# A change to a kernel

A Trainium2 kernel in Tile for eight cores. Each change is traced through the code before it is run; then its result is given, and at the end why.

## The inputs

From the reference program:

~~~python
D_MODEL = 2048
BATCH = 1
SEQ = 256
DEPTH = 1
ATTN_HEADS = 16
ATTN_HEAD_DIM = 128
ATTN_W = ATTN_HEADS * ATTN_HEAD_DIM
SSM_HEADS = 32
SSM_HEAD_DIM = 64
SSM_W = SSM_HEADS * SSM_HEAD_DIM
MIX_W = ATTN_W + SSM_W
SSM_GROUPS = 8
SSM_HEADS_PER_GROUP = SSM_HEADS // SSM_GROUPS
SSM_STATE = 128
CONV_WIDTH = 5
CONV_DIM = SSM_W + 2 * SSM_GROUPS * SSM_STATE
CHUNK = 128
IN_W = 3 * ATTN_W + SSM_W + CONV_DIM + 2 * SSM_HEADS
DILATED_PATTERNS = ((128, 1), (512, 4), (2048, 16))
BLK = 64
NUM_BUCKETS = 32
MAX_DISTANCE = 1024
NEG_INF = -1e30
D_FF = 4 * D_MODEL
EPS = 1e-6
kernel_name = "hybrid_dilated_attn_ssd_block"
_drawn_inputs = setup_float32
def setup_float32(seed: int = 0) -> dict:
    key = jax.random.key(0)
    ks = jax.random.split(key, 20)
    f32 = jnp.float32
    nrm = lambda k, shape, s: jax.random.normal(k, shape, f32) * s
    dt0 = jnp.exp(jax.random.uniform(ks[8], (DEPTH, 2, SSM_HEADS), f32,
                                     math.log(1e-3), math.log(1e-1)))
    return {
        "x": nrm(ks[0], (BATCH, SEQ, D_MODEL), 1.0),
        "norm_mix_g": 1.0 + nrm(ks[1], (DEPTH, D_MODEL), 0.02),
        "w_in": nrm(ks[2], (DEPTH, D_MODEL, IN_W), D_MODEL ** -0.5),
        "q_norm_g": 1.0 + nrm(ks[3], (DEPTH, ATTN_HEAD_DIM), 0.02),
        "k_norm_g": 1.0 + nrm(ks[4], (DEPTH, ATTN_HEAD_DIM), 0.02),
        "rel_bias": nrm(ks[5], (NUM_BUCKETS, ATTN_HEADS), 0.5),
        "conv_w": nrm(ks[6], (DEPTH, CONV_WIDTH, CONV_DIM), CONV_WIDTH ** -0.5),
        "conv_b": nrm(ks[7], (DEPTH, CONV_DIM), 0.01),
        "dt_bias": dt0 + jnp.log(-jnp.expm1(-dt0)),
        "a_log": jnp.log(jax.random.uniform(ks[9], (DEPTH, 2, SSM_HEADS), f32, 1.0, 16.0)),
        "d_skip": 1.0 + nrm(ks[10], (DEPTH, SSM_HEADS), 0.1),
        "ssd_norm_g": 1.0 + nrm(ks[11], (DEPTH, SSM_W), 0.02),
        "w_out": nrm(ks[12], (DEPTH, MIX_W, D_MODEL), MIX_W ** -0.5),
        "norm_mlp_g": 1.0 + nrm(ks[13], (DEPTH, D_MODEL), 0.02),
        "w_up": nrm(ks[14], (DEPTH, D_MODEL, D_FF), D_MODEL ** -0.5),
        "w_down": nrm(ks[15], (DEPTH, D_FF, D_MODEL), D_FF ** -0.5),
    }
def setup_float32(seed=0):
    import zlib
    import numpy as np
    out = dict(_drawn_inputs(seed))
    spreads = {}
    factors = {'norm_mix_g': 2.921,
     'q_norm_g': 8.0,
     'k_norm_g': 8.0,
     'conv_b': 5.512,
     'ssd_norm_g': 4.533,
     'norm_mlp_g': 3.404}
    for name, (base, spread) in spreads.items():
        noise = np.random.default_rng([zlib.crc32(name.encode()), seed]).standard_normal(out[name].shape)
        drawn = base * np.exp(spread * noise) if base else spread * noise
        out[name] = __import__('jax').numpy.asarray(drawn.astype(out[name].dtype))
    for name, factor in factors.items():
        out[name] = (out[name] * factor).astype(out[name].dtype)
    return out
def setup_inputs():
    return {k: jnp.asarray(v).astype(jnp.bfloat16) for k, v in setup_float32(0).items()}
~~~

## The kernel

This version passes the check below.

~~~python
import math
import numpy as np
import ml_dtypes
import concourse.bass as bass
import concourse.tile as tile
from concourse.masks import make_identity
from concourse import mybir
BF = mybir.dt.bfloat16
F32 = mybir.dt.float32
AL = mybir.AluOpType
AF = mybir.ActivationFunctionType
AX = mybir.AxisListType
FR = mybir.dt.float32r
F16 = mybir.dt.float16
EPS = 1e-6
GROUPS = [list(range(8))]
def input_shard_spec():
    c = ("core_a", "core_b", "hbm")
    return {
        "rel_bias": (None, c),
        "dt_bias": (None, None, c),
        "a_log": (None, None, c),
        "d_skip": (None, c),
        "ssd_norm_g": (None, c),
        "norm_mlp_g": (None, c),
        "w_out": (None, None, c),
        "w_up": (None, None, c),
        "w_down": (None, None, c),
    }
def _consts():
    d = np.arange(512) - 255
    nb, max_exact = 16, 8
    n = np.abs(d)
    nf = np.maximum(n, 1).astype(np.float32)
    large = max_exact + (np.log(nf / np.float32(max_exact)) / np.float32(math.log(1024 / max_exact))
                         * np.float32(nb - max_exact)).astype(np.int32)
    large = np.minimum(large, nb - 1)
    bucket = (d > 0) * nb + np.where(n < max_exact, n, large)
    onehot = (np.arange(32)[:, None] == bucket[None, :]).astype(np.float32)
    mult = (n <= 64).astype(np.int64) + (d % 4 == 0) + (d % 16 == 0)
    logc = np.where(mult > 0, np.log(np.maximum(mult, 1)), -1e30).astype(np.float32)
    hi = logc.astype(ml_dtypes.bfloat16).astype(np.float32)
    lo_ = np.where(mult > 0, logc - hi, 0.0)
    onehot = np.concatenate([onehot, hi[None], lo_[None]]).astype(ml_dtypes.bfloat16)
    return onehot
def kernel(tc, ins, outs):
    nc = tc.nc
    onehot_np = _consts()
    onehot_d = nc.inline_tensor(onehot_np, name="conehot")
    x, w_in = ins["x"], ins["w_in"]
    out = outs[0]
    with (
        tc.sbuf_pool(name="sb", bufs=1) as sb,
        tc.psum_pool(name="ps", bufs=8) as pp,
        tc.tile_pool(name="dr", bufs=1, space=bass.MemoryType.DRAM) as dr,
        tc.manual_schedule(engines={mybir.EngineType.PE}),
    ):
        def ps(name, dt=F32):
            return pp.tile([128, 512] if dt == F32 else [128, 1024], dt, name=name, tag="ps")
        def rsqrt(o, i, bias=0.0):
            nc.scalar.activation(o, i, AF.Ln, bias=bias)
            return nc.scalar.activation(o, o, AF.Exp, scale=-0.5)
        def dep(cls, inst, deps):
            for d in deps:
                tc.add_manual_dep(inst.ins, d.ins.name,
                                  mybir.DependencyInfo(cls, mybir.DependencyReason.DATA), reason="order")
            return inst
        def after(inst, *deps):
            return dep(mybir.DependencyClass.Sync, inst, deps)
        def behind(inst, *deps):
            return dep(mybir.DependencyClass.NoSync, inst, deps)
        nc.scalar.preload_act_table_set("natural_log_exp_and_others")
        eps = sb.tile([128, 1], F32, name="eps")
        nc.vector.memset(eps[:], EPS)
        warm = sb.tile([128, 128], BF, name="warm", tag="ysq")
        nc.vector.memset(warm[:], 0.0)
        xt = sb.tile([128, 2, 2048], BF, name="xt", tag="xt")
        def xload(q, g):
            q.dma_start(out=xt[:, :, g * 512:(g + 1) * 512],
                        in_=x[0, :, g * 512:(g + 1) * 512].rearrange("(t p) c -> p t c", p=128))
        xload(nc.sync, 0)
        grow = sb.tile([16, 128], BF, name="grow")
        nc.scalar.dma_start(out=grow[:], in_=ins["norm_mix_g"][0, :].rearrange("(r c) -> r c", c=128))
        xload(nc.scalar, 1)
        identt = sb.tile([128, 128], BF, name="identt")
        make_identity(nc, identt[:])
        ident = identt[:]
        revt = sb.tile([128, 128], BF, name="revt")
        rev = revt[:]
        relb = sb.tile([34, 2], BF, name="relb")
        nc.vector.memset(relb[32:34, :], 1.0)
        nc.scalar.dma_start(out=relb[0:32, :], in_=ins["rel_bias"][:, :])
        onehot = sb.tile([34, 512], BF, name="onehot", tag="oh")
        nc.scalar.dma_start(out=onehot[:], in_=onehot_d[:, :])
        pid = nc.sync.partition_id()
        pidg = nc.gpsimd.partition_id()
        wqk = sb.tile([128, 2, 16, 256], BF, name="wqk", tag="wqk")
        wq, wk = wqk[:, 0], wqk[:, 1]
        wct = sb.tile([128, 16, 512], BF, name="wc", tag="wc")
        wc = wct[:]
        wB = sb.tile([128, 2, 16, 256], BF, name="wB", tag="wB")
        wv, wz = wB[:, 0], wB[:, 1]
        wdt = sb.tile([128, 16, 64], BF, name="wdt")
        def wload(dst, start, n, i, kk=8):
            nc.sync.dma_start(
                out=dst[:, i * kk:(i + 1) * kk, :],
                in_=w_in[0, i * kk * 128:(i + 1) * kk * 128, bass.ds(start, n)].rearrange("(k p) c -> p k c", p=128))
        Q0, K0 = pid * 256, pid * 256 + 2048
        wload(wq, Q0, 256, 0, 4)
        wload(wk, K0, 256, 0, 4)
        wload(wq, Q0, 256, 1, 4)
        xload(nc.sync, 2)
        wload(wk, K0, 256, 1, 4)
        xload(nc.sync, 3)
        wload(wq, Q0, 256, 2, 4)
        wload(wq, Q0, 256, 3, 4)
        wload(wk, K0, 256, 1)
        for i in range(2):
            wload(wc[:, :, 0:256], pid * 256 + 8192, 256, i)
        nc.sync.dma_start(out=wdt[:, :, 0:36],
                          in_=w_in[0, :, bass.ds(pid * 4 + 12288, 36)].rearrange("(k p) c -> p k c", p=128))
        for i in range(2):
            wload(wc[:, :, 256:384], pid * 128 + 10240, 128, i)
        for i in range(2):
            wload(wc[:, :, 384:512], pid * 128 + 11264, 128, i)
        crow = sb.tile([24, 128], BF, name="crow")
        for c in range(4):
            off = [0, 128, 2048, 3072][c]
            step = 256 if c < 2 else 128
            nc.gpsimd.dma_start(out=crow[c * 5:5 + c * 5, :],
                                in_=ins["conv_w"][0, :, bass.ds(pidg * step + off, 128)])
        cb_w = ins["conv_b"]
        nc.gpsimd.dma_start(out=crow[20:22, :], in_=cb_w[0, bass.ds(pidg * 256, 256)].rearrange("(r c) -> r c", c=128))
        nc.gpsimd.dma_start(out=crow[22:23, :], in_=cb_w[0:1, bass.ds(pidg * 128 + 2048, 128)])
        nc.gpsimd.dma_start(out=crow[23:24, :], in_=cb_w[0:1, bass.ds(pidg * 128 + 3072, 128)])
        dtb = sb.tile([128, 8], BF, name="dtb")
        nc.gpsimd.dma_start(out=dtb[:], in_=ins["dt_bias"][0:1].rearrange("o d h -> o (d h)").to_broadcast([128, 8]))
        alog = sb.tile([128, 8], BF, name="alog")
        nc.gpsimd.dma_start(out=alog[:], in_=ins["a_log"][0:1].rearrange("o d h -> o (d h)").to_broadcast([128, 8]))
        prow = sb.tile([6, 128], BF, name="prow")
        nc.gpsimd.dma_start(out=prow[4:5, :], in_=ins["q_norm_g"][:, :])
        nc.gpsimd.dma_start(out=prow[5:6, :], in_=ins["k_norm_g"][:, :])
        cst = sb.tile([128, 384], BF, name="cst")
        U, ones, L_ = [cst[:, i * 128:(i + 1) * 128] for i in range(3)]
        nc.gpsimd.memset(cst[:], 1.0)
        nc.gpsimd.memset(rev, 0.0)
        for o, cm, base, op, fill, st in ((U, -1, 0, AL.is_ge, 0.0, 1), (L_, 1, 0, AL.is_ge, 0.0, -1), (rev, 1, -127, AL.not_equal, 1.0, 1)):
            nc.gpsimd.affine_select(out=o, in_=o, compare_op=op, fill=fill, base=base, pattern=[[st, 128]], channel_multiplier=cm)
        o256 = sb.tile([128, 128], BF, name="o256")
        nc.vector.memset(o256[:], 1.0 / 256.0)
        onesr = sb.tile([128, 128], FR, name="onesr")
        nc.gpsimd.tensor_scalar(onesr[:], o256[:], 256.0, None, AL.mult)
        xp = sb.tile([128, 4, 260], BF, name="xp")
        nc.vector.memset(xp[:, :, 0:2], 0.0)
        nc.vector.memset(xp[:, :, 258:260], 0.0)
        wm_ps = ps("wm_ps")
        for i in range(6):
            nc.tensor.matmul(wm_ps[:], lhsT=warm[:], rhs=warm[:, 0:1].to_broadcast([128, 512]), start=True, stop=True)
        gT = sb.tile([128, 16], F32, name="gT")
        def gtr():
            gT_ps = ps("gT_ps", BF)
            nc.tensor.transpose(gT_ps[:, 0:16], grow[:], ident[0:16, 0:16])
            nc.vector.tensor_copy(gT[:], gT_ps[:, 0:16])
        hT = sb.tile([128, 16, 256], BF, name="hT")
        ha = hv = None
        def xtr(kg):
            nonlocal ha, hv
            if kg == 0:
                gtr()
            tp = [ps(f"xT{kg}{e}", BF) for e in range(2)]
            for j in range(4):
                k = kg * 4 + j
                for t in range(2):
                    o = (j // 2) * 256 + t * 128
                    nc.tensor.transpose(tp[j % 2][:, o:o + 128], xt[:, t, k * 128:(k + 1) * 128], ident)
            for j in range(4):
                k = kg * 4 + j
                src = tp[j % 2][:, (j // 2) * 256:(j // 2) * 256 + 256]
                if j % 2 == 0:
                    hv = nc.vector.tensor_scalar(hT[:, k, :], src, gT[:, k:k + 1], None, AL.mult)
                else:
                    ha = nc.scalar.activation(hT[:, k, :], src, AF.Copy, scale=gT[:, k:k + 1])
        q_ps, k_ps = ps("q_ps"), ps("k_ps")
        def qkproj(o, w, k0, n=4):
            for k in range(k0, k0 + n):
                for t in range(2):
                    nc.tensor.matmul(o[:, t * 256:(t + 1) * 256], lhsT=hT[:, k, t * 128:(t + 1) * 128], rhs=w[:, k, :],
                                     start=(k == 0 and t == 0), stop=(k == 15 and t == 1))
        xtr(0)
        for i in range(2):
            nc.tensor.matmul(wm_ps[:, 0:256], lhsT=warm[:], rhs=warm[:, 0:1].to_broadcast([128, 256]), start=True, stop=True)
        qkproj(q_ps, wq, 0)
        xtr(1)
        qkproj(k_ps, wk, 0)
        qkproj(q_ps, wq, 4)
        xtr(2)
        qkproj(k_ps, wk, 4)
        xtr(3)
        rb_ps = ps("rb_ps")
        nc.tensor.matmul(rb_ps[0:2, :], lhsT=relb[:], rhs=onehot[:], start=True, stop=True)
        rbt = sb.tile([2, 2, 512], BF, name="rbt", tag="zt")
        cT_ps = ps("cT_ps", BF)
        nc.tensor.transpose(cT_ps[:, 0:24], crow[:], ident[0:24, 0:24])
        cT = sb.tile([128, 24], F32, name="cT")
        qkproj(q_ps, wq, 8, 8)
        revs = sb.tile([128, 64], BF, name="revs")
        for i in range(2):
            pr = slice(i * 64, i * 64 + 64)
            nc.gpsimd.tensor_copy(revs[pr, :], rev[pr, 64 - i * 64:128 - i * 64])
        identf = sb.tile([128, 128], F16, name="identf")
        nc.gpsimd.tensor_copy(identf[:], ident)
        nc.sync.dma_start(out=prow[0:2, :], in_=ins["norm_mlp_g"][0, :].rearrange("(r c) -> r c", c=128))
        nc.sync.dma_start(out=prow[2:4, :], in_=ins["ssd_norm_g"][0, :].rearrange("(r c) -> r c", c=128))
        dsk = sb.tile([128, 4], BF, name="dsk")
        nc.sync.dma_start(out=dsk[:], in_=ins["d_skip"][0:1, :].to_broadcast([128, 4]))
        for i in range(2):
            wload(wz, pid * 256 + 6144, 256, i)
        for i in range(2):
            wload(wv, pid * 256 + 4096, 256, i)
        wo = sb.tile([128, 32, 256], BF, name="wo")
        for i in (2, 3, 0, 1):
            nc.sync.dma_start(out=wo[:, i * 8:(i + 1) * 8, :],
                              in_=ins["w_out"][0, i * 1024:(i + 1) * 1024, :].rearrange("(k p) c -> p k c", p=128))
        wu0 = sb.tile([128, 8, 1024], BF, name="wu0")
        wuc = [wu0]
        wus = ins["w_up"][0].rearrange("(r c p) n -> c p r n", c=2, p=128)
        def load_up(c, i, n=2, o=0):
            return nc.sync.dma_start(out=wuc[c][:, i * 2 + o:i * 2 + o + n, :], in_=wus[c, :, i * 2 + o:i * 2 + o + n, :])
        uplate = [lambda: load_up(0, 3), lambda: load_up(1, 0, 1), lambda: load_up(1, 0, 1, 1)] + [lambda i=i: load_up(1, i) for i in range(1, 4)]
        junk = sb.tile([128, 2, 2048], BF, name="junk", tag="M")
        ssx = sb.tile([128, 2], F32, name="ssx")
        behind(nc.scalar.activation(junk[:, 0], xt[:, 0, :], AF.Square, accum_out=ssx[:, 0:1]), ha)
        behind(nc.vector.scalar_tensor_tensor(junk[:, 1], xt[:, 1, :], 1.0, xt[:, 1, :], AL.mult, AL.mult, accum_out=ssx[:, 1:2]), hv)
        ms1 = sb.tile([128, 2], F32, name="ms1")
        nc.vector.tensor_scalar(ms1[:], ssx[:], 1.0 / 2048.0, EPS, AL.mult, AL.add)
        s1 = sb.tile([128, 2], F32, name="s1")
        rsqrt(s1[:], ms1[:])
        em1 = sb.tile([128, 2], F32, name="em1")
        nc.vector.tensor_scalar(em1[:], ms1[:], EPS, None, AL.mult)
        dg = sb.tile([128, 2, 128], FR, name="dg")
        for t in range(2):
            dgl = nc.vector.tensor_scalar(dg[:, t, :], ident, s1[:, t:t + 1], None, AL.mult)
        nc.scalar.activation(rbt[:, 0, :], rb_ps[0:2, :], AF.Copy)
        behind(nc.vector.tensor_scalar(cT[:], cT_ps[:, 0:24], 0.5, None, AL.mult), dgl)
        nc.vector.tensor_tensor(rbt[:, 1, :], rb_ps[0:2, :], rbt[:, 0, :], AL.subtract)
        diagw = sb.tile([128, 6, 128], BF, name="diagw")
        for j in range(6):
            q = 15 + j if j < 5 else 23
            nc.gpsimd.tensor_scalar(diagw[:, j, :], ident, cT[:, q:q + 1], None, AL.mult)
        xown = sb.tile([128, 2, 256], BF, name="xown")
        nc.gpsimd.tensor_copy(xown[:], xt[:, :, bass.ds(pidg * 256, 256)])
        rbd = dr.tile([2, 2, 512], BF, name="rbd")
        nc.gpsimd.dma_start(out=rbd[:].rearrange("l h n -> h l n"), in_=rbt[:])
        R = sb.tile([128, 960], BF, name="R", tag="R")
        src = rbd[:]
        win = bass.AP(tensor=src.tensor, offset=src.offset, ap=[[1024, 2], [1, 64], [1, 960]])
        Abc = sb.tile([128, 8], F32, name="Abc")
        behind(nc.scalar.activation(Abc[:], alog[:], AF.Exp), ha)
        behind(nc.vector.tensor_scalar(Abc[:], Abc[:], -1.0, None, AL.mult), hv)
        qkproj(k_ps, wk, 8, 8)
        dt_ps = ps("dt_ps")
        s1bc_ps = ps("s1bc_ps")
        nc.tensor.matmul(s1bc_ps[:, 0:256], lhsT=onesr[:], rhs=dg[:].rearrange("p a b -> p (a b)"), start=True, stop=True)
        s1bc = sb.tile([128, 256], F32, name="s1bc")
        nc.vector.tensor_copy(s1bc[:], s1bc_ps[:, 0:256])
        qn = sb.tile([128, 2, 4, 128], F16, name="qn", tag="wu1")
        sq = sb.tile([128, 2, 4, 128], BF, name="sq", tag="t4")
        ssq = sb.tile([128, 2, 4], F32, name="ssq")
        rs = sb.tile([128, 2, 4], F32, name="rs")
        for t in range(2):
            for i in range(2):
                o = t * 256 + i * 128
                nc.scalar.activation(sq[:, t, i, :], q_ps[:, o:o + 128], AF.Square, accum_out=ssq[:, t, i:i + 1])
                nc.scalar.activation(sq[:, t, 2 + i, :], k_ps[:, o:o + 128], AF.Square, accum_out=ssq[:, t, 2 + i:3 + i])
        nc.vector.scalar_tensor_tensor(rs[:], ssq[:], 1.0 / 128.0, em1[:].unsqueeze(2).to_broadcast([128, 2, 4]), AL.mult, AL.add)
        ri = rsqrt(rs[:].rearrange("p a b -> p (a b)"), rs[:].rearrange("p a b -> p (a b)"))
        pT = sb.tile([128, 6], F32, name="pT")
        MLPG, SSDG = 0, 2
        qg = sb.tile([128, 1], F32, name="qg")
        xc = sb.tile([128, 4, 256], BF, name="xc")
        def proj(pj, c, k0=0, k1=16):
            cc = 0
            for k in range(k0, k1):
                nc.tensor.matmul(pj[:, cc * 256:(cc + 1) * 256], lhsT=wc[:, k, c * 128:(c + 1) * 128], rhs=hT[:, k, :],
                                 start=(k == 0), stop=(k == 15))
        def xmul(pj, c):
            cc = 0
            return nc.vector.tensor_tensor(xp[:, c, 2:258], pj[:, cc * 256:(cc + 1) * 256], s1bc[:], AL.mult)
        acc = sb.tile([128, 4, 256], F32, name="acc", tag="t1")
        ee = sb.tile([128, 2, 256], F32, name="ee", tag="y")
        def tap0(c):
            nc.scalar.activation(acc[:, c, :], xp[:, c, 0:256], AF.Identity, scale=cT[:, c * 5:c * 5 + 1], bias=cT[:, 20 + c:21 + c])
        def tap(c, *js):
            for j in js:
                nc.vector.scalar_tensor_tensor(acc[:, c, :], xp[:, c, j:j + 256], cT[:, c * 5 + j:c * 5 + j + 1], acc[:, c, :], AL.mult, AL.add)
        def silu1(c, src=None):
            e = ee[:, c % 2, :]
            i = acc[:, c, :] if src is None else src
            ti = nc.scalar.activation(e, i, AF.Tanh)
            return ti, nc.vector.scalar_tensor_tensor(xc[:, c, :], e, 1.0, i, AL.add, AL.mult)
        def conv_pe(c):
            cv = ps("cv_ps")
            o = cv[:, 0:256]
            nc.tensor.matmul(o, lhsT=diagw[:, 5, :], rhs=ones[:, 0:1].to_broadcast([128, 256]), start=True, stop=False)
            for j in range(5):
                nc.tensor.matmul(o, lhsT=diagw[:, j, :], rhs=xp[:, c, j:j + 256], start=False, stop=(j == 4))
            return o
        def dtproj():
            for t in range(2):
                for k in range(16):
                    nc.tensor.matmul(dt_ps[:, t * 8:t * 8 + 8], lhsT=hT[:, k, t * 128:(t + 1) * 128], rhs=wdt[:, k, :].rearrange("p (d c) -> p d c", d=2)[:, :, 0:4], start=(k == 0), stop=(k == 15))
        xbc = [ps(f"xbc{c}") for c in range(2)]
        proj(xbc[0], 0, 0, 8)
        dtproj()
        proj(xbc[0], 0, 8, 16)
        proj(xbc[1], 1)
        dtt = sb.tile([128, 2, 8], F32, name="dtt")
        for t in range(2):
            nc.vector.scalar_tensor_tensor(dtt[:, t, :], dt_ps[:, t * 8:t * 8 + 8], s1[:, t:t + 1], dtb[:], AL.mult, AL.add)
        dta = sb.tile([128, 2, 8], F32, name="dta")
        dtd = nc.vector.scalar_tensor_tensor(dta[:], dtt[:], -1.0, dtt[:], AL.mult, AL.max)
        nc.scalar.activation(dta[:], dta[:], AF.Exp, scale=-1.0)
        dtl = nc.scalar.activation(dta[:], dta[:], AF.Ln, bias=1.0)
        dt = sb.tile([128, 2, 8], F32, name="dt")
        nc.vector.scalar_tensor_tensor(dt[:], dtt[:], 0.0, dta[:], AL.max, AL.add)
        av = sb.tile([128, 2, 8], F32, name="av")
        ahl = sb.tile([128, 2, 2, 8], BF, name="ahl")
        nc.vector.tensor_tensor(av[:], dt[:], Abc[:].unsqueeze(1).to_broadcast([128, 2, 8]), AL.mult)
        nc.vector.tensor_copy(ahl[:, 0, :, :], av[:])
        ah = nc.vector.tensor_tensor(ahl[:, 1, :, :], av[:], ahl[:, 0, :, :], AL.subtract)
        lnd = sb.tile([128, 2, 8], F32, name="lnd")
        nc.vector.tensor_scalar(lnd[:], dt[:], 1e-30, None, AL.max)
        li = nc.scalar.activation(lnd[:], lnd[:], AF.Ln)
        for t in range(2):
            behind(nc.vector.tensor_tensor(qn[:, t, 0:2, :], q_ps[:, t * 256:(t + 1) * 256].rearrange("p (a b) -> p a b", a=2),
                                    rs[:, t, 0:2].unsqueeze(2).to_broadcast([128, 2, 128]), AL.mult), dtd)
            for i in range(2):
                o = t * 256 + i * 128
                behind(nc.scalar.activation(qn[:, t, 2 + i, :], k_ps[:, o:o + 128], AF.Copy, scale=rs[:, t, 2 + i:3 + i]), dtl)
        behind(xmul(xbc[0], 0), ah)
        tap0(0)
        tap(0, 1)
        pre0 = behind(nc.scalar.preload_act_table_set("exp_and_others"), li, ri)
        W = sb.tile([128, 2, 4, 128], BF, name="W")
        Wt = sb.tile([128, 4, 128], BF, name="Wt")
        for s in range(2):
            def wmul(o, m, d):
                nc.gpsimd.tensor_tensor(o, m.unsqueeze(1).to_broadcast([128, 4, 128]),
                                        dt[:, s, d * 4:d * 4 + 4].unsqueeze(2).to_broadcast([128, 4, 128]), AL.mult)
            wmul(W[:, s], U, 0)
            wmul(Wt[:], L_, 1)
            wl = nc.gpsimd.tensor_tensor(W[:, s], W[:, s], Wt[:], AL.add)
        dskh = sb.tile([128, 2], F32, name="dskh")
        for hh in range(2):
            pr = slice(hh * 64, hh * 64 + 64)
            behind(nc.gpsimd.tensor_copy(dskh[pr, :], dsk[pr, :].rearrange("p (c h) -> p h c", h=2)[:, hh]), wl)
        dgd = sb.tile([128, 2, 128], BF, name="dgd")
        for c in range(2):
            dgi = nc.gpsimd.tensor_scalar(dgd[:, c, :], ident, dskh[:, c:c + 1], None, AL.mult)
        cs_ps = ps("cs_ps")
        def cum(o, lt, t, c0):
            for hl in range(2):
                nc.tensor.matmul(o, lhsT=lt, rhs=ahl[:, hl, t, c0:c0 + 4], start=(hl == 0), stop=(hl == 1))
        for t in range(2):
            cum(cs_ps[:, t * 8:t * 8 + 4], U, t, 0)
            cum(cs_ps[:, t * 8 + 4:t * 8 + 8], L_, t, 4)
        cum(cs_ps[:, 16:20], ones, 0, 0)
        cum(cs_ps[:, 20:24], ones, 1, 4)
        bd = sb.tile([128, 2, 8], F32, name="bd")
        nc.vector.tensor_tensor(bd[:].rearrange("p a b -> p (a b)"), lnd[:].rearrange("p a b -> p (a b)"), cs_ps[:, 0:16], AL.subtract)
        ncs = sb.tile([128, 2, 8], F32, name="ncs")
        nc.vector.tensor_scalar(ncs[:].rearrange("p a b -> p (a b)"), cs_ps[:, 0:16], -1.0, None, AL.mult)
        bo = sb.tile([128, 2, 4], F32, name="bo")
        nc.vector.tensor_tensor(bo[:, 0, :], cs_ps[:, 16:20], bd[:, 0, 0:4], AL.add)
        nc.vector.tensor_tensor(bo[:, 1, :], cs_ps[:, 20:24], bd[:, 1, 4:8], AL.add)
        E = sb.tile([128, 2, 4, 256], BF, name="E")
        D = sb.tile([128, 2, 4, 128], F32, name="D", tag="t4")
        behind(nc.gpsimd.dma_start(out=R[:], in_=win), wl)
        for i in range(3):
            after(load_up(0, i), dgi)
        dec = {}
        def decay(t, d):
            o = dec[t, d] = ps(f"dec{t}{d}")
            for h in range(4):
                for hl in range(2):
                    nc.tensor.matmul(o[:, h * 128:(h + 1) * 128], lhsT=ahl[:, hl, t, d * 4 + h:d * 4 + h + 1].to_broadcast([128, 128]),
                                     rhs=L_ if d else U, start=(hl == 0), stop=(hl == 1))
        def expo(s):
            lb = 1 - s
            for h in range(4):
                eo = nc.scalar.activation(E[:, s, h, lb * 128:(lb + 1) * 128], dec[lb, s][:, h * 128:(h + 1) * 128], AF.Exp, bias=bo[:, s, h:h + 1])
            return eo
        def expd_h(t, h):
            hb = slice(h * 128, h * 128 + 128)
            nc.scalar.activation(t1s[t][:, h, :], dec[t, 1][:, hb], AF.Identity, bias=ncs[:, t, 4 + h:5 + h])
            nc.vector.scalar_tensor_tensor(D[:, t, h, :], dec[t, 0][:, hb], ncs[:, t, h:h + 1], t1s[t][:, h, :], AL.add, AL.min)
        def expd(t):
            nc.scalar.activation(E[:, t, :, t * 128:(t + 1) * 128], D[:, t], AF.Exp)
            nc.gpsimd.tensor_tensor(E[:, t, :, t * 128:(t + 1) * 128], E[:, t, :, t * 128:(t + 1) * 128], W[:, t], AL.mult)
        t1s = [sb.tile([128, 4, 128], F32, name=f"t1{t}", tag=f"t1d{t}") for t in range(2)]
        for t, d in ((0, 0), (0, 1), (1, 0), (1, 1)):
            decay(t, d)
        xmul(xbc[1], 1)
        tap0(1)
        for h in range(4):
            expd_h(0, h)
            if h < 3:
                tap(0, 2 + h)
        expd(0)
        xbc += [ps(f"xbc{c}") for c in range(2, 4)]
        proj(xbc[2], 2)
        for h in range(4):
            expd_h(1, h)
            if h < 3:
                tap(1, 1 + h)
        expd(1)
        xmul(xbc[2], 2)
        tap(1, 4)
        tap0(2)
        silu1(0)
        expo(0)
        silu1(1)
        tap(2, 1)
        proj(xbc[3], 3)
        xmul(xbc[3], 3)
        eo = expo(1)
        tap(2, 2, 3, 4)
        tB = silu1(2)
        z_ps = ps("z_ps")
        def zproj(c, k0, k1):
            for k in range(k0, k1):
                nc.tensor.matmul(z_ps[:, c * 256:(c + 1) * 256], lhsT=wz[:, k, c * 128:(c + 1) * 128], rhs=hT[:, k, :],
                                 start=(k == 0), stop=(k == 15))
        zproj(0, 0, 16)
        tC = silu1(3, conv_pe(3))
        pT_ps = ps("pT_ps", BF)
        nc.tensor.transpose(pT_ps[:, 0:6], prow[:], ident[0:6, 0:6])
        behind(nc.vector.tensor_copy(pT[:], pT_ps[:, 0:6]), tB[1], tC[1])
        nc.vector.tensor_scalar(qg[:], pT[:, 4:5], 1.0 / math.sqrt(128.0), None, AL.mult)
        xs_ps = ps("xs_ps", BF)
        for s in range(2):
            for c in range(2):
                nc.tensor.transpose(xs_ps[:, s * 256 + c * 128:s * 256 + c * 128 + 128], xc[:, c, s * 128:(s + 1) * 128], ident)
        xs = sb.tile([128, 2, 256], BF, name="xs", tag="xs")
        behind(nc.scalar.activation(xs[:].rearrange("p a b -> p (a b)"), xs_ps[:, 0:512], AF.Copy), tB[0])
        zproj(1, 0, 8)
        late = sb.tile([128, 16, 256], BF, name="late", tag="wc")
        M = late[:, 0:8, :].rearrange("p (s h) l -> p s h l", s=2)
        cb_ps = ps("cb_ps")
        cbs = sb.tile([128, 2, 256], BF, name="cbs")
        for s in range(2):
            nc.tensor.matmul(cb_ps[:, s * 256:(s + 1) * 256], lhsT=xc[:, 2, s * 128:(s + 1) * 128], rhs=xc[:, 3, :], start=True, stop=True)
        ci = nc.scalar.activation(cbs[:].rearrange("p a b -> p (a b)"), cb_ps[:], AF.Copy)
        zproj(1, 8, 16)
        for s in range(2):
            mi = nc.vector.tensor_tensor(M[:, s], E[:, s], cbs[:, s, :].unsqueeze(1).to_broadcast([128, 4, 256]), AL.mult)
        z = sb.tile([128, 2, 256], F32, name="z", tag="z")
        zf = z[:].rearrange("p a b -> p (a b)")
        zo = nc.vector.scalar_tensor_tensor(z[:], z_ps[:].rearrange("p (a b) -> p a b", a=2), 0.5,
                                       s1bc[:].unsqueeze(1).to_broadcast([128, 2, 256]), AL.mult, AL.mult)
        behind(zo, mi)
        qkT = sb.tile([128, 4, 256], FR, name="qkT", tag="t1")
        for g in range(2):
            qkT_ps = ps(f"qkT_ps{g}", F16)
            for i in range(2):
                for t in range(2):
                    nc.tensor.transpose(qkT_ps[:, i * 256 + t * 128:i * 256 + t * 128 + 128], qn[:, t, g * 2 + i, :], identf[:])
            o = qkT[:, g * 2:g * 2 + 2, :].rearrange("p a b -> p (a b)")
            if g == 0:
                qe = nc.scalar.activation(o, qkT_ps[:, 0:512], AF.Copy, scale=qg[:])
                ez = sb.tile([128, 512], F32, name="ez", tag="th")
                zi = nc.scalar.activation(ez[:], zf, AF.Tanh)
            else:
                qe = nc.scalar.activation(o, qkT_ps[:, 0:512], AF.Copy, scale=pT[:, 5:6])
        pre6 = behind(nc.scalar.preload_act_table_set("natural_log_exp_and_others"), zi, ci, qe)
        nc.vector.scalar_tensor_tensor(zf, ez[:], 1.0, zf, AL.add, AL.mult)
        wuc.append(sb.tile([128, 8, 1024], BF, name="wu1", tag="wu1"))
        v_pss = [ps("v_ps0")]
        vv = sb.tile([128, 2, 256], BF, name="vv")
        def vproj(t, k0=0, k1=16):
            for k in range(k0, k1):
                nc.tensor.matmul(v_pss[t][:, 0:256], lhsT=hT[:, k, t * 128:(t + 1) * 128], rhs=wv[:, k, :],
                                 start=(k == 0), stop=(k == 15))
        vproj(0, 0, 8)
        y_ps = ps("y_ps")
        for c in range(2):
            def yo(hh):
                return y_ps[hh * 64:hh * 64 + 64, c * 256:(c + 1) * 256]
            for s in range(2):
                for hh in range(2):
                    h = 2 * c + hh
                    nc.tensor.matmul(yo(hh), lhsT=xs[:, s, h * 64:(h + 1) * 64], rhs=M[:, s, h, :], start=(s == 0), stop=False)
            for hh in range(2):
                nc.tensor.matmul(yo(hh), lhsT=dgd[:, c, hh * 64:hh * 64 + 64], rhs=xc[:, c, :], start=False, stop=True)
        y = sb.tile([128, 2, 256], F32, name="y", tag="y")
        ysq = sb.tile([128, 2, 256], BF, name="ysq", tag="ysq")
        yqs = []
        for c in range(2):
            nc.vector.tensor_tensor(y[:, c, :], y_ps[:, c * 256:(c + 1) * 256], z[:, c, :], AL.mult)
            yqs.append(behind(nc.scalar.activation(ysq[:, c, :], y[:, c, :], AF.Square), pre6))
        yn_ps = ps("yn_ps")
        rst = sb.tile([128, 256], F32, name="rst")
        mixS = sb.tile([128, 512], BF, name="mixS")
        gA = sb.tile([128, 8, 512], BF, name="gA")
        gS = sb.tile([128, 8, 512], BF, name="gS")
        gX = [sb.tile([128, 8, 256], BF, name=f"gX{c}") for c in range(2)]
        gQ = sb.tile([128, 8, 2], F32, name="gQ")
        gH01 = sb.tile([128, 2, 8, 512], BF, name="gH01", tag="wqk")
        gH2 = sb.tile([128, 8, 512], BF, name="gH2", tag="xt")
        gH3 = sb.tile([128, 2, 8, 256], BF, name="gH3", tag="M")
        gH = [gH01[:, 0], gH01[:, 1], gH2[:]]
        half = [slice(0, 256), slice(256, 512)]
        gO = [gA[:, :, half[t]] for t in range(2)]
        shared = [gA[:], gS[:], gX[0][:], gX[1][:], gQ[:], gH01[:], gH2[:], gH3[:]]
        with tc.collective(replica_groups=GROUPS, shared_outs=shared, sems=16) as cc:
            used = iter(range(16))
            def gather(*pairs):
                i = next(used)
                inc = sum(cc.remote_dma_broadcast_einops(d, s_, remote_sem=cc.sems[i], repeat="R p f -> S p R f") for d, s_ in pairs)
                cc.wait_inc(cc.sems[i], inc, acquire=[d for d, _ in pairs])
            P = sb.tile([128, 2, 2, 256], BF, name="P", tag="P")
            nmx = sb.tile([128, 4], F32, name="nmx")
            den = sb.tile([128, 4], F32, name="den")
            rden = sb.tile([128, 4], F32, name="rden")
            vproj(0, 8, 16)
            def vcopy(t):
                return nc.scalar.activation(vv[:, t, :], v_pss[t][:, 0:256], AF.Copy, scale=s1[:, t:t + 1])
            v0 = behind(vcopy(0), *yqs)
            s_pss = [ps(f"s_ps{h}") for h in range(2)]
            for h in range(2):
                s_ps = s_pss[h]
                for qb in range(2):
                    o = s_ps[:, qb * 256:(qb + 1) * 256]
                    nc.tensor.matmul(o, lhsT=qkT[:, h, qb * 128:(qb + 1) * 128], rhs=qkT[:, 2 + h, :], start=(qb == 0), stop=False)
            v_pss.append(ps("v_ps1"))
            vproj(1, 0, 3)
            for c in range(2):
                nc.tensor.matmul(yn_ps[:, 0:256], lhsT=o256[:], rhs=ysq[:, c, :], start=(c == 0), stop=(c == 1))
            for h in range(2):
                s_ps = s_pss[h]
                for qb in range(2):
                    o = s_ps[:, qb * 256:(qb + 1) * 256]
                    ro = 128 - qb * 128
                    for b in range(2):
                        ob = ro + 64 - 64 * b
                        nc.tensor.matmul(o[64 * b:64 * b + 64], lhsT=revs[:], rhs=R[:, h * 512 + ob:h * 512 + ob + 256], start=False, stop=(qb == 1))
            ri2 = rsqrt(rst[:], yn_ps[:, 0:256], eps[:])
            def negmax(h, q0, q1):
                nc.vector.tensor_reduce(nmx[:, h * 2 + q0:h * 2 + q1], s_pss[h][:, q0 * 256:q1 * 256].rearrange("p (a b) -> p a b", b=256),
                                        AX.X, AL.max, negate=True)
            negmax(0, 0, 2)
            for c in range(2):
                nc.vector.scalar_tensor_tensor(mixS[:, half[c]], y[:, c, :], pT[:, SSDG + c:SSDG + 1 + c], rst[:], AL.mult, AL.mult)
                for q in ((half[1],) if c else (slice(0, 128), slice(128, 256))):
                    gather((gS[:, :, q], mixS[:, q]))
                if c == 0:
                    negmax(1, 0, 2)
            vproj(1, 3, 16)
            for h in range(2):
                s_ps = s_pss[h]
                for qb in range(2):
                    i = h * 2 + qb
                    pe = nc.scalar.activation(P[:, h, qb, :], s_ps[:, qb * 256:(qb + 1) * 256], AF.Exp, bias=nmx[:, i:i + 1], accum_out=den[:, i:i + 1])
                    behind(pe, ri2)
                nc.vector.reciprocal(rden[:, h * 2:h * 2 + 2], den[:, h * 2:h * 2 + 2])
                for qb in range(2):
                    i = h * 2 + qb
                    nc.vector.tensor_scalar(P[:, h, qb, :], P[:, h, qb, :], rden[:, i:i + 1], None, AL.mult)
            PT = sb.tile([128, 2, 2, 256], BF, name="PT")
            pt_pss = [ps(f"pt_ps{h}", BF) for h in range(2)]
            o_pss = [ps(f"o_ps{h}") for h in range(2)]
            x2_ps = [ps(f"x2_ps{c}") for c in range(2)]
            def xinit(c):
                for t in range(2):
                    nc.tensor.matmul(x2_ps[c][:, t * 128:(t + 1) * 128], lhsT=xown[:, t, c * 128:(c + 1) * 128], rhs=ident, start=(t == 0), stop=False)
            def transp(h):
                pt_ps = pt_pss[h]
                for kb in range(2):
                    for qb in range(2):
                        o = kb * 256 + qb * 128
                        nc.tensor.transpose(pt_ps[:, o:o + 128], P[:, h, qb, kb * 128:(kb + 1) * 128], ident)
                nc.vector.tensor_copy(PT[:, h].rearrange("p a b -> p (a b)"), pt_ps[:, 0:512])
            xinit(0)
            xinit(1)
            transp(0)
            vcopy(1)
            mixA = sb.tile([128, 512], BF, name="mixA")
            def pv(h):
                for kb in range(2):
                    nc.tensor.matmul(o_pss[h][:, 0:256], lhsT=vv[:, kb, h * 128:(h + 1) * 128], rhs=PT[:, h, kb, :],
                                     start=(kb == 0), stop=(kb == 1))
                ma = nc.scalar.activation(mixA[:, half[h]], o_pss[h][:, 0:256], AF.Copy)
                gather((gA[:, :, half[h]], mixA[:, half[h]]))
                return ma
            wd01 = sb.tile([128, 2, 2, 8, 256], BF, name="wd01", tag="wB")
            wd = [wd01[:, 0], wd01[:, 1]]
            wds = ins["w_down"][0].rearrange("(r i m p) n -> i m p r n", r=8, i=4, m=2)
            def load_down(i, m, r0=0, r1=8):
                return nc.sync.dma_start(out=wd[i][:, m, r0:r1], in_=wds[i, m, :, r0:r1])
            def outp(c, w0, g, hh, last=False, r0=0, r1=8):
                for r in range(r0, r1):
                    nc.tensor.matmul(x2_ps[c][:, 0:256], lhsT=wo[:, w0 + r * 2 + hh, c * 128:(c + 1) * 128], rhs=g[:, r, half[hh]],
                                     start=False, stop=(last and r == 7))
            def outs0(c, t):
                q = slice(t * 128, t * 128 + 128)
                for r in range(8):
                    nc.tensor.matmul(x2_ps[c][:, q], lhsT=wo[:, 16 + r * 2, c * 128:(c + 1) * 128], rhs=gS[:, r, q], start=False, stop=False)
            outs0(0, 0)
            transp(1)
            pv(0)
            outs0(1, 0)
            ma = pv(1)
            for w in uplate[:2]:
                after(w(), ma)
            outs0(0, 1)
            outs0(1, 1)
            x2T = sb.tile([128, 2, 256], BF, name="x2T")
            x2g = sb.tile([128, 2, 256], BF, name="x2g")
            x2s = sb.tile([128, 2, 256], BF, name="x2s")
            for c in range(2):
                outp(c, 16, gS, 1, r0=2 * c)
                outp(c, 0, gA, 0)
                if c == 0:
                    outp(1, 16, gS, 1, r1=2)
                outp(c, 0, gA, 1, last=True)
                o = x2_ps[c][:, 0:256]
                xg = nc.vector.tensor_scalar(x2g[:, c, :], o, pT[:, MLPG + c:MLPG + 1 + c], None, AL.mult)
                gather((gX[c][:], x2g[:, c, :]))
                if c == 0:
                    for w in uplate[2:5]:
                        after(w(), xg)
                nc.scalar.activation(x2s[:, c, :], o, AF.Square)
                nc.vector.tensor_copy(x2T[:, c, :], o)
            wd23 = sb.tile([128, 2, 2, 8, 256], BF, name="wd23", tag="wo")
            wd += [wd23[:, 0], wd23[:, 1]]
            after(uplate[5](), xg)
            for i, m in ((0, 0), (0, 1), (1, 0), (1, 1)):
                after(load_down(i, m), xg)
            act = late[:, 8:16, :]
            up_ps = [ps(f"up_ps{i}") for i in range(4)]
            def upmm(c, r, m):
                kt = r * 2 + c
                nc.tensor.matmul(up_ps[m // 2][:, (m % 2) * 256:(m % 2) * 256 + 256], lhsT=wuc[c][:, r, m * 128:(m + 1) * 128],
                                 rhs=gX[c][:, r, :], start=(kt == 0 and m % 2 == 0), stop=(kt == 15 and m % 2 == 1))
            for r in range(8):
                for m in range(8):
                    upmm(0, r, m)
                if r == 3:
                    sx_ps = ps("sx_ps")
                    for t in range(2):
                        for c in range(2):
                            nc.tensor.matmul(sx_ps[:, t:t + 1], lhsT=x2s[:, c, t * 128:(t + 1) * 128], rhs=ones[:, 0:1], start=(c == 0), stop=(c == 1))
                    sxo = sb.tile([128, 2], F32, name="sxo")
                    nc.vector.tensor_copy(sxo[:], sx_ps[:, 0:2])
                    xk_ps = ps("xk_ps", BF)
                    for t in range(2):
                        for c in range(2):
                            nc.tensor.transpose(xk_ps[:, t * 256 + c * 128:t * 256 + c * 128 + 128], x2T[:, c, t * 128:(t + 1) * 128], ident)
                    x2k = sb.tile([128, 2, 256], BF, name="x2k", tag="oh")
                    nc.scalar.activation(x2k[:].rearrange("p a b -> p (a b)"), xk_ps[:, 0:512], AF.Copy)
            for i in range(4):
                for r in range(8):
                    for mm in range(2):
                        upmm(1, r, i * 2 + mm)
                rl = sb.tile([128, 512], F32, name=f"rl{i}", tag="z" if i % 2 else "th")
                nc.scalar.activation(rl[:], up_ps[i][:], AF.Relu)
                av_ = act[:, i * 2:i * 2 + 2, :].rearrange("p a b -> p (a b)")
                if i < 3:
                    ai = nc.vector.scalar_tensor_tensor(av_, up_ps[i][:], 0.0, rl[:], AL.max, AL.mult)
                    gather((gH[i], av_), *(((gQ[:], sxo[:]),) if i == 1 else ()))
                else:
                    at = av_.rearrange("p (t m f) -> p t m f", t=2, m=2)
                    v4 = [v.rearrange("p (m t f) -> p t m f", m=2, t=2) for v in (up_ps[i][:], rl[:])]
                    for t in range(2):
                        nc.vector.scalar_tensor_tensor(at[:, t], v4[0][:, t], 0.0, v4[1][:, t], AL.max, AL.mult)
                        gather((gH3[:, t], av_[:, t * 256:(t + 1) * 256]))
                if i < 2:
                    after(load_down(2, i), ai)
                if i == 2:
                    for m in range(2):
                        after(load_down(3, m), ai)
            ssum = sb.tile([128, 2], F32, name="ssum")
            nc.vector.tensor_reduce(ssum[:], gQ[:].rearrange("p r t -> p t r"), AX.X, AL.add)
            s2 = sb.tile([128, 2], F32, name="s2")
            nc.vector.tensor_scalar(ssum[:], ssum[:], 1.0 / 2048.0, EPS, AL.mult, AL.add)
            nc.vector.reciprocal(s2[:], ssum[:])
            one, three = ((0, 256),), ((0, 128), (128, 192), (192, 256))
            dn = {(t, c0): ps(f"dn{t}{c0}") for t, c0 in ((0, 0), (1, 0), (1, 128), (1, 192))}
            def down(i, t, cols):
                for q in range(16):
                    m, r = divmod(q, 8)
                    hs = gH3[:, t, r, m * 128:m * 128 + 128] if i == 3 else gH[i][:, r, m * 256 + t * 128:m * 256 + t * 128 + 128]
                    for c0, c1 in cols:
                        nc.tensor.matmul(dn[t, c0][:, c0:c1], lhsT=hs, rhs=wd[i][:, m, r, c0:c1],
                                         start=(i == 0 and q == 0), stop=(i == 3 and q == 15))
            def final(t, c0, c1):
                fo = sb.tile([128, c1 - c0], BF, name=f"fo{t}{c0}")
                fi = nc.vector.scalar_tensor_tensor(fo[:], dn[t, c0][:, c0:c1], s2[:, t:t + 1], x2k[:, t, c0:c1], AL.mult, AL.add)
                gather((gO[t][:, :, c0:c1], fo[:]))
                return fi
            def store(t):
                return nc.sync.dma_start(out=out[0, t * 128:(t + 1) * 128, :].rearrange("p (r f) -> p r f", r=8), in_=gO[t])
            for i in range(3):
                down(i, 0, one)
                down(i, 1, three)
            down(3, 0, one)
            final(0, 0, 256)
            for c in three:
                down(3, 1, (c,))
                final(1, *c)
            store(0)
            store(1)
~~~

## The check

Each version is built for the chip and then run in the instruction-level simulator with its race detector on. The run must end, and the outputs must be finite and agree with the reference within bounds. A version can fail by a data race, a semaphore race, a deadlock, NaN or inf, wrong values, a read of memory that it has not written, or a refusal by the build. The simulator fills memory that was never written with NaN and refuses most reads of bytes that still belong to an earlier tile. Tile gives a tile its slot at its first write; tiles of one tag take their slots in the order in which the code first writes them, while other ready work may be reordered; a deadlock over slots is found when the kernel is built.

## Change 1, to the kernel above

~~~diff
--- before.py
+++ after.py
@@ -550,7 +550,7 @@
                                         AX.X, AL.max, negate=True)
             negmax(0, 0, 2)
             for c in range(2):
-                nc.vector.scalar_tensor_tensor(mixS[:, half[c]], y[:, c, :], pT[:, SSDG + c:SSDG + 1 + c], rst[:], AL.mult, AL.mult)
+                (nc.gpsimd if c else nc.vector).scalar_tensor_tensor(mixS[:, half[c]], y[:, c, :], pT[:, SSDG + c:SSDG + 1 + c], rst[:], AL.mult, AL.mult)
                 for q in ((half[1],) if c else (slice(0, 128), slice(128, 256))):
                     gather((gS[:, :, q], mixS[:, q]))
                 if c == 0:
@@ -562,10 +562,12 @@
                     i = h * 2 + qb
                     pe = nc.scalar.activation(P[:, h, qb, :], s_ps[:, qb * 256:(qb + 1) * 256], AF.Exp, bias=nmx[:, i:i + 1], accum_out=den[:, i:i + 1])
                     behind(pe, ri2)
+            def pscale(h):
                 nc.vector.reciprocal(rden[:, h * 2:h * 2 + 2], den[:, h * 2:h * 2 + 2])
                 for qb in range(2):
                     i = h * 2 + qb
                     nc.vector.tensor_scalar(P[:, h, qb, :], P[:, h, qb, :], rden[:, i:i + 1], None, AL.mult)
+            pscale(0)
             PT = sb.tile([128, 2, 2, 256], BF, name="PT")
             pt_pss = [ps(f"pt_ps{h}", BF) for h in range(2)]
             o_pss = [ps(f"o_ps{h}") for h in range(2)]
@@ -583,6 +585,7 @@
             xinit(0)
             xinit(1)
             transp(0)
+            pscale(1)
             vcopy(1)
             mixA = sb.tile([128, 512], BF, name="mixA")
             def pv(h):
~~~

### Trace

1. The diff in order.
 - Hunk 1: `mixS[:, half[c]]` for c=1 moves from `nc.vector` to `nc.gpsimd`. It touches `mixS` columns 256:512, `y[:, 1, :]`, `pT[:, 3:4]` and `rst`, and feeds the third `gather`.
 - Hunk 2: the reciprocal and two scalings per head become `pscale(h)`, defined after the exp loop. `pscale(0)` runs there, touching `rden`, `den` and `P`.
 - Hunk 3: `pscale(1)` is called after `transp(0)` and before `vcopy(1)`. No tile, tag, PSUM bank or semaphore index is added.

2. Hunk 1, operands. Does GpSimd touch PSUM? `y` is `sb.tile([128, 2, 256], F32`, `pT` is `sb.tile([128, 6], F32`, `rst` is `sb.tile([128, 256], F32` and `mixS` is `sb.tile([128, 512], BF`. All four are SBUF. The PSUM read of `y_ps` stays on the vector engine, and `yn_ps` is read by the scalar engine in `rsqrt(rst[:], yn_ps[:, 0:256], eps[:])`. The Trainium skill's PSUM page bars GpSimd from PSUM only, so that bar is not met.

3. Is the instruction form legal on GpSimd? The kernel already issues `tensor_scalar` there with a [128,1] fp32 pointer (`cT[:, q:q + 1]`) and `tensor_tensor` with two SBUF inputs. The new form combines one pointer scalar, two fp32 tensors of [128,256], two multiplies and a bf16 output. Shapes agree: 256 columns in each, 128 partitions starting at 0. The Trainium skill does not say whether this exact two-stage opcode exists on GpSimd. No printed line refuses it, so a residual build risk remains.

4. Are its inputs written and ordered? `y[:, 1, :]` comes from the vector multiply at c=1. `pT` comes from the copy of `pT_ps[:, 0:6]`, and column SSDG+1 = 3 lies inside 6. `rst` is finished by the Exp in `rsqrt`. Each is a tracked tile access, so Tile gives GpSimd waits on the vector and scalar engines. Every Q7 core works on its own 16 partitions here, and no preceding Pool output is read across cores.

5. The gathers. At c=0, q takes 0:128 and 128:256; at c=1 it takes 256:512. The third gather reads exactly the columns GpSimd writes, and its dependency follows the tile's writer. Count over the kernel: 3 for gS, 2 for gA, 2 for gX, 3 for gH, 2 for gH3 and 4 final make 16, equal to `sems=16`; each still takes the same index in the same code order.

6. Could GpSimd hang if the broadcasts or waits share its queue? The engine issuing them is not printed. The new instruction depends on `y`, `pT` and `rst`, all local and earlier than any gather. Even behind the first two gathers' waits, every core has sent those from vector-written columns, so no core waits on another core's GpSimd result to send them. No cycle forms.

7. Shared port: does a DVE instruction with two SBUF inputs against this op threaten anything? The SBUF page describes a lock that costs time, not data. It delays work only.

8. Hunk 2, h=0: the exps for i=0,1 fill `P[:, 0]` and `den[:, 0:2]`; `pscale(0)` then takes `rden[:, 0:2]` and scales both blocks, before `transp(0)` reads `P[:, 0, qb]`. For h=1 the exps, i=2,3, are still issued in the loop, writing `den[:, 2:4]`; the closure binds its own h and i, so late binding cannot alter them.

9. Hunk 3: does a reader of `P[:, 1]` come before `pscale(1)`? The sole reader is `transp(1)`, issued after `outs0(0, 0)`, and `pscale(1)` precedes it in code. `transp(0)` reads only h=0. So no unscaled probabilities reach `PT[:, 1]`.

10. Slots. `pscale` holds no PSUM tile; `s_pss[1]` is released by its exps as before. First writes on the fixed PE order remain x2_ps0, x2_ps1, pt0, then pt1, o0, o1. `pscale(1)` may sit behind the `PT[:, 0]` copy on the vector queue; that copy waits for transposes of head 0 and their slot, which depend on nothing that `pscale(1)` produces. No slot cycle.

11. Weighing: data order is kept at both moved sites, arithmetic is the same per element, and no semaphore or slot changes hands. The riskiest access is the GpSimd write of `mixS[:, 256:512]`, closed by the tracked read in `gather((gS[:, :, q], mixS[:, q]))`. The leftover doubt is acceptance of that opcode on GpSimd by the build; a pass is expected.

Verdict before the run: it passes the check (chance of passing: 79 in 100).

### Result

The version was refused by the build.

~~~text
ValueError: I-818: Engine Pool is invalid for TensorScalarPtr instruction. Must be DVE. A scalar_tensor_tensor runs only on the Vector engine (DVE), and the compiler refuses the program. Use nc.vector.scalar_tensor_tensor
~~~

## Trying a fix

The message says that a `scalar_tensor_tensor` becomes a `TensorScalarPtr` instruction that engine Pool cannot take and that must be on DVE. Change 1 turned the writer of `mixS[:, half[c]]` into `(nc.gpsimd if c else nc.vector).scalar_tensor_tensor(...)`, so for c=1 the fused form is put on Pool and the build stops there. Every other `scalar_tensor_tensor` in the kernel is on `nc.vector`. The hunks around `pscale` are not named by the message. A repair has to leave the c=1 scaling on GpSimd with operations that the kernel already builds there: `tensor_scalar` with an fp32 pointer, as for `diagw`, and `tensor_tensor`, as for `W`. Going back to `nc.vector` would undo the move. Holding the first product in `y[:, 1, :]` needs no new tile.

~~~diff
--- before.py
+++ after.py
@@ -551,5 +551,9 @@
             negmax(0, 0, 2)
             for c in range(2):
-                (nc.gpsimd if c else nc.vector).scalar_tensor_tensor(mixS[:, half[c]], y[:, c, :], pT[:, SSDG + c:SSDG + 1 + c], rst[:], AL.mult, AL.mult)
+                if c:
+                    nc.gpsimd.tensor_scalar(y[:, c, :], y[:, c, :], pT[:, SSDG + c:SSDG + 1 + c], None, AL.mult)
+                    nc.gpsimd.tensor_tensor(mixS[:, half[c]], y[:, c, :], rst[:], AL.mult)
+                else:
+                    nc.vector.scalar_tensor_tensor(mixS[:, half[c]], y[:, c, :], pT[:, SSDG + c:SSDG + 1 + c], rst[:], AL.mult, AL.mult)
                 for q in ((half[1],) if c else (slice(0, 128), slice(128, 256))):
                     gather((gS[:, :, q], mixS[:, q]))
~~~

Both Pool forms already build elsewhere in the kernel, and the product order stays `y` times `pT` times `rst` with an fp32 intermediate. The new risk is the overwrite of `y[:, 1, :]`: its other reader, the Square into `ysq`, comes earlier in the code, so Tile makes the overwrite wait. No slot, SBUF byte or semaphore is added. A fault that the refusal hid, in the Pool order near the gathers or in `pscale(1)`, remains possible but unlikely. Chance of passing: 88 in 100.

The patched version passed the check.

The run confirms that the two Pool forms build and that this version, with both `pscale` calls in place, passes the check; it was not run on a chip. The patch cures the fault. It gives up the single fused instruction on GpSimd and, by writing in place, any overlap of the gain multiply with the Square that reads `y[:, 1, :]`; a separate fp32 tile would keep that overlap. No run tested the `pscale` hunks alone.

## Why change 1 failed

The deciding rule is that `scalar_tensor_tensor` is an instruction of the Vector engine alone, whatever memory its operands are in. It comes from the build's message. Before the change both trips of the `mixS` loop named `nc.vector`, which is what kept these lines legal; the trip c=0 still does. Operand shapes, ordering and semaphores play no part in the refusal.

On a chip. The build refuses this version, so no program exists and nothing reaches a chip.

The trace in hindsight. Step 3 went wrong. It named the unknown, then went on because "No printed line refuses it". Legality of two simpler forms, `tensor_scalar` and `tensor_tensor`, was carried over to a fused form that is a different instruction.

The printed code gave a hint, not proof: every `scalar_tensor_tensor` in the starting kernel is on `nc.vector`, while the compute instructions written on `nc.gpsimd` are `tensor_scalar`, `tensor_tensor`, `tensor_copy`, `memset` and `affine_select`. The engine rule itself is one that someone who knows the instruction set would apply on sight.

Step 11 did name this opcode as the leftover doubt, yet ranked the `mixS` write as the riskiest access. Step 5's total of 16 gathers is right (3+2+2+3+2+4). The patched version passed with the moved `pscale(1)`, in line with steps 8 and 9.

To carry over. When an operation is moved to another engine, check that this exact instruction is allowed there; here `scalar_tensor_tensor` is Vector-only, although `tensor_scalar` and `tensor_tensor` on SBUF operands both run on Pool.
